# A change to a kernel

A Trainium2 kernel in Tile. Each change is traced through the code before it is run; then its result is given, and at the end why.

## The inputs

From the reference program:

~~~python
D_MODEL = 1024
BATCH = 1
SEQ = 1024
DEPTH = 2
N_MIXERS = 4
ROPE_THETA = 500000.0
Q_BLOCK = 128
LN_EPS = 1e-5
RMS_EPS = 1e-6
MAX_POS_OFFSET = 4096
DIFF_HEADS = 8
DIFF_HEAD_DIM = 64
FOX_HEADS = 16
FOX_HEAD_DIM = 64
MLA_HEADS = 16
MLA_NOPE = 64
MLA_ROPE = 32
MLA_V = 64
MLA_Q_RANK = 384
MLA_KV_RANK = 256
MOBA_HEADS = 16
MOBA_HEAD_DIM = 64
MOBA_BLOCK = 256
MOBA_TOPK = 3
MOBA_Q_CHUNK = 32
PARTIAL_ROT = 64 // 4
D_FF = 2816
CONV_WIDTH = 3
DEEPNORM_ALPHA = (2 * DEPTH) ** 0.25
DEEPNORM_BETA = (8 * DEPTH) ** -0.25
kernel_name = 'hybrid_interleaved_diff_fox_mla_moba_convffn'
~~~

The reference program's inputs, by name, type and shape:

~~~text
x: float32 [1, 1024, 1024]
positions: int32 [1, 1024]
diff_w_qkv: float32 [1, 1024, 3072]
diff_lambda_q1: float32 [1, 64]
diff_lambda_k1: float32 [1, 64]
diff_lambda_q2: float32 [1, 64]
diff_lambda_k2: float32 [1, 64]
diff_subln_g: float32 [1, 128]
diff_w_o: float32 [1, 1024, 1024]
fox_w_in: float32 [1, 1024, 3088]
fox_b_f: float32 [1, 16]
fox_w_o: float32 [1, 1024, 1024]
mla_w_down: float32 [0, 1024, 672]
mla_q_norm_g: float32 [0, 384]
mla_kv_norm_g: float32 [0, 256]
mla_w_uq: float32 [0, 384, 1536]
mla_w_ukv: float32 [0, 256, 2048]
mla_w_o: float32 [0, 1024, 1024]
moba_w_qkv: float32 [0, 1024, 3072]
moba_w_o: float32 [0, 1024, 1024]
ffn_w_in: float32 [2, 1024, 5632]
ffn_conv_w: float32 [2, 3, 2816]
ffn_conv_b: float32 [2, 2816]
ffn_w_out: float32 [2, 2816, 1024]
ln1_g: float32 [2, 1024]
ln1_b: float32 [2, 1024]
ln2_g: float32 [2, 1024]
ln2_b: float32 [2, 1024]
~~~

## The kernel

This version passes the check below. Parts that the changes do not touch are left out, as marked.

~~~python
import math
from contextlib import ExitStack
from itertools import chain
from functools import partial
import numpy as np
import concourse.bass as bass
from concourse import mybir
F32 = mybir.dt.float32
F32R = mybir.dt.float32r
BF16 = mybir.dt.bfloat16
I32 = mybir.dt.int32
AF = mybir.ActivationFunctionType
ALU = mybir.AluOpType
AX = mybir.AxisListType
PSUM = bass.MemoryType.PSUM
DRAM = bass.MemoryType.DRAM
P = 128
S = 1024
D = 1024
KT = D // P
NP = 8
FF = 2816
NF = FF // P
DH = 64
ALPHA = math.sqrt(2.0)
LN_EPS = 1e-5
RMS_EPS = 1e-6
LAM_INIT = 0.2
BIG = 3.0e38
ROPE_THETA = 500000.0
# ... lines 31 to 38 stand in the diff
LAG, VLAG, W_C = 1, 0, (6, 6)
FL = 1
TR = ((0, 1), (2, 3, 4), (5, 6, 7), ())
PIN = 1
PSF, PSN, PN17 = (0,), 3, 0
PN1, PN2, PN3 = 256, 0, 256
PF = (0, 0, 0, 0)
S2, S3 = 1, 1
# ... lines 47 to 53 stand in the diff
        self.tc, self.nc = tc, tc.nc
        self.i, self.out = ins, out
        pool = lambda **k: ctx.enter_context(tc.tile_pool(**k))
        self.cp = pool(name="const", bufs=1)
        self.xp = pool(name="act", bufs=16)
        self.wp = pool(name="wgt", bufs=3)
        self.qp = pool(name="qkv", bufs=7)
        self.tp = pool(name="tmp", bufs=4)
        self.pp = pool(name="prob", bufs=5)
        self.tt = pool(name="probT", bufs=3)
        self.lp = pool(name="bcast", bufs=2)
        self.sp = pool(name="small", bufs=8)
        self.ps = pool(name="psS", bufs=2, space=PSUM)
        self.pm = pool(name="psM", bufs=4, space=PSUM)
        self.dr = pool(name="scr", bufs=1, space=DRAM)
        self.nid, self.late = 0, None
    def nm(self, s):
        self.nid += 1
        return f"{s}_{self.nid}"
    def small(self, w=1, tag="sm", bufs=8):
        return self.sp.tile([P, w], F32, tag=f"{tag}{w}", name=self.nm(tag), bufs=bufs)
    def tmp(self, dt=F32, pool=None, tag="t", **k):
        return (pool or self.tp).tile([P, 1024], dt, tag=tag, name=self.nm(tag), **k)
    def split(self, hi, lo, src, scale=None, pin=False):
        nc = self.nc
        i = nc.scalar.activation(hi, src, AF.Copy, scale=1.0 if scale is None else scale)
        if pin:
            self.tc.keep_in_program_order(i)
        if scale is None:
            nc.vector.tensor_tensor(lo, src, hi.bitcast(F32), op=ALU.subtract)
        else:
            nc.vector.scalar_tensor_tensor(
                lo, src, scale, hi.bitcast(F32), op0=ALU.mult, op1=ALU.subtract)
    def mm3(self, out, wh, wl, xh, xl, start, stop, onto=False):
        mm = partial(self.nc.tensor.matmul, skip_group_check=onto)
        mm(out, wh, xh, start=start, stop=False)
        mm(out, wh, xl, start=False, stop=False)
        mm(out, wl, xh, start=False, stop=stop)
    def weight(self, src):
        return self.cut(self.fetch(src))
    def fetch(self, src):
        st = self.wp.tile([P, 1024], F32, tag="wst", name=self.nm("wst"), bufs=2)
        self.nc.sync.dma_start(st, src)
        return st
    def cut(self, st, alt=None, pin=False):
        if alt:
            wh, wl = alt
        else:
            wh = self.wp.tile([P, 1024], F32R, tag="wh", name=self.nm("wh"))
            wl = self.wp.tile([P, 1024], F32R, tag="wl", name=self.nm("wl"))
        self.split(wh, wl, st, pin=pin)
        return wh, wl
    def consts(self):
        nc, cp, i = self.nc, self.cp, self.i
        self.ident = cp.tile([P, P], F32, name="ident")
        nc.sync.dma_start(self.ident, i["ident"])
        mask = self.tp.tile([P, 512], F32, tag="sq", name=self.nm("sp"), bufs=1)[:, :P]
        nc.sync.dma_start(mask, i["mask"])
        self.mask = cp.tile([P, S], BF16, name="mask")
        nc.gpsimd.memset(self.mask[:, :S - P], 0.0)
        nc.vector.tensor_scalar(self.mask[:, S - P:], mask, -1.0, None, op0=ALU.mult)
        self.qz = [[cp.tile([P, P], F32R, name=f"qz{h}{b}") for b in range(2)] for h in range(2)]
        for h in range(2):
            for t in self.qz[h]:
                nc.gpsimd.memset(t[64 - 64 * h:128 - 64 * h, :].bitcast(F32), 0.0)
        self.nz = [0, 0]
        self.ones = cp.tile([P, P], F32R, name="ones")
# ... lines 121 to 242 left out
    def step(self):
        next(self.fill, None)
        self.pulse()
    def pulse(self):
        for e in self.queue:
            e[0] -= 1
        due = [e for e in self.queue if e[0] <= 0]
        self.queue = [e for e in self.queue if e[0] > 0]
        for e in due:
            e[1]()
    def ahead(self, i):
        if i < len(self.slabs):
            self.stage[i] = self.fetch(self.slabs[i])
    def ready(self, i, pin=False):
        if i in self.stage:
            self.w[i] = self.cut(self.stage.pop(i), pin=pin)
    def first_loads(self):
        nc = self.nc
        st = [self.wp.tile([P, 1024], F32, tag="wst", name=self.nm("wst"), bufs=2) for _ in range(2)]
        for s in range(2):
            self.w[s] = [self.wp.tile([P, 1024], F32R, tag=t, name=self.nm(t)) for t in ("wh", "wl")]
        for n in range(2):
            for s in range(2):
                ns = slice(n * 512, n * 512 + 512)
                nc.sync.dma_start(st[s][:, ns], self.slabs[s][:, ns])
                self.split(*[t[:, ns] for t in self.w[s]], st[s][:, ns])
                self.load_x(0, (4 * n + 2 * s,))
        self.rope_tables()
        for n in range(2):
            self.raw[4 + 2 * n, 1] = self.tmp(pool=self.wp, tag="wst", bufs=2)
        self.load_x(1)
    def first_pair_rotary(self, t):
        H, lo, hi = KT // 2, slice(0, 512), slice(512, 1024)
        dst = [self.tmp() for s in range(2)]
        self.xh, self.xl = {}, {}
        with self.tc.tile_critical(no_gpsimd_drain=True):
            self.nc.scalar.preload_act_table_set("trig_and_small")
        self.rope_angles()
        pt = lambda: self.tmp(pool=self.tt, tag="pt")
        self.raw = {(0, 0): pt(), (2, 0): self.tmp(pool=self.pp, tag="p"), (0, 1): pt(), (2, 1): pt()}
        self.first_loads()
        self.consts()
        self.rt = self.lp.tile([P, 1024], F32, tag="lg", name="rt")
        self.lam()
        pool = self.nc.gpsimd.dma_start
        sync = lambda *a: self.tc.keep_in_program_order(self.nc.sync.dma_start(*a))
        x, wv, B = self.i["xT"], self.i["wv0"], {}
        tiles = [self.qp.tile([P, 1024], F32, tag="q1", name=self.nm("vw")) for _ in range(7)] + [self.tmp()]
        pick = lambda kt, c: [self.raw[kt + n, c][:, ns] for n in (0, 2) for ns in (lo, hi)]
        s1, s2, s3 = pick(4, 1), pick(0, 0), pick(0, 1)
        c12 = [self.tmp(pool=self.pp, tag="p") for _ in range(4)]
        hold = t[5:7] + [self.tp.tile([P, 1024], F32R, tag="of", name=self.nm("vs"), bufs=1)]
        def weights(c):
            for r, ns in ((1, lo), (2, hi)):
                for k in range(H):
                    B[r, c, k] = tiles[4 * c - 4 + k][:, ns]
                    sync(B[r, c, k], wv[r * H - H + k][:, c * 512 - 512:c * 512])
        weights(1)
        weights(2)
        for n in (0, 2):
            a11, a21, a22 = self.raw[n, 0], self.raw[n, 1], self.raw[4 + n, 1]
            for d, y, z in ((a22, a21, a22), (a21, a21, a11), (a11, a11, a22)):
                self.nc.vector.tensor_tensor(d, y, z, op=ALU.add)
        steps = self.value_steps(0, B, (s1, s2, s3), lambda k: pool(s2[k], x[:, H + k, lo], accum_op=ALU.add),
                                 c12, hold)
        r = {"t": self.rt}
        for c in range(2):
# ... lines 310 to 315 stand in the diff
        for c in range(2):
            for j in range(2):
                self.after(V_ROT[c] - V_GA, self.gather, dst, r, c, j)
            self.after(V_ROT[c], self.turn, dst, r, c)
            for j in range(2):
                self.after(V_CUT[c], self.halves, dst, t, c, j)
        steps.run(4)
        steps.drains()
        steps.run(-4)
        self.ahead(2)
        steps.run(-2)
        self.load_values(0, 0, t)
        self.ahead(3)
        self.ready(2)
        steps.run(-1)
        self.ready(3)
        steps.run()
    def project_rotary(self, p, t):
        dst, r, i = [None] * 2, {"t": self.rt}, 2 * p
        for n, (s, c) in enumerate(((0, 0), (1, 0), (0, 1), (1, 1))):
            if n % 2:
                self.ahead(i + 2 + n // 2)
                self.after(5, self.ready, i + 2 + n // 2, True)
            if p == NP - 1 and n > 1:
                self.out_ahead(0, n - 2)
            ps = self.mbank()
            yield from self.dense_steps(ps, *self.w[i + s], c)
            if c == 0:
                dst[s] = self.tmp()
            self.after(D_EV, self.result, 0, p, s, c, ps, dst[s], t)
            self.after(D_EV + (5 if n == 0 else 1), self.gather, dst, r, c, s)
            if s == 1:
                self.after(D_ROT[c], self.turn, dst, r, c)
                for j in range(2):
                    self.after(D_CUT[c][j], self.halves, dst, t, c, j)
            if c:
                del self.w[i + s]
    def first_pair(self, l, t):
        H, lo, hi = KT // 2, slice(0, 512), slice(512, 1024)
        nc = self.nc
        sync, pool = nc.sync.dma_start, nc.gpsimd.dma_start
        for i in range(2):
            self.w[i] = self.weight(self.slabs[i])
        B, wv = {}, self.i["wv1"]
        def weights(c, tiles):
            for k in range(H):
                for r, ns in ((1, lo), (2, hi)):
                    B[r, c, k] = tiles[k][:, ns]
            for r in (1, 2):
                for k in range(H):
                    sync(B[r, c, k], wv[r * H - H + k][:, c * 512 - 512:c * 512])
        (s1, s2, s3), c12 = ([], [], []), []
        hold = t[5:7] + [self.tp.tile([P, 1024], F32R, tag="of", name=self.nm("vs"), bufs=1)]
        def add(d, kt, c):
            for x in (self.xh, self.xl):
                pool(d, x[kt, c].bitcast(F32), accum_op=ALU.add)
        steps = self.value_steps(l, B, (s1, s2, s3), lambda k: add(s2[k], H + k, 0), c12, hold)
        weights(1, [self.qp.tile([P, 1024], F32, tag="q0", name=self.nm("vw")) for _ in range(H)])
        for k in range(H):
            y = self.tmp(pool=self.wp, tag="wst", bufs=2) if k < 2 else self.tmp(pool=self.tt, tag="pt")
            s1.append(y[:, lo])
            s3.append(y[:, hi])
        for k in range(H):
            sync(s1[k], self.xh[k, 0].bitcast(F32))
            pool(s1[k], self.xl[k, 0].bitcast(F32), accum_op=ALU.add)
        def project(c):
            for s in range(2):
# ... lines 383 to 391 left out
        for n in range(H):
            steps.run(n + 1)
# ... lines 394 to 401 left out
        steps.drains()
# ... lines 403 to 406 left out
        steps.run(-4)
        self.ahead(2)
        steps.run(-2)
        self.load_values(l, 0, t)
        self.ahead(3)
        tb = self.forget_base()
        self.ready(2)
        steps.run(-1)
        self.forget_sums(t, tb)
        self.ready(3)
        steps.run()
    def value_steps(self, l, B, sums, fourth, c12, hold):
# ... lines 419 to 422 left out
        self.vv = [self.dr.tile([NP, P, KT, P], F32, name=f"vv{l}{f}") for f in range(2)]
# ... lines 424 to 429 left out
        def make(m, k):
            nonlocal n_s
            if m == 5:
                sub(B[1, 1, k], B[1, 1, k], B[1, 2, k])
            elif m == 6:
                neg(B[1, 1, k], B[1, 1, k], B[2, 2, k])
            elif m == 7:
                sub(B[1, 2, k], B[2, 2, k], B[1, 2, k])
            elif m == 4:
                neg(B[2, 1, k], B[1, 1, k], B[2, 1, k])
            w = B[{1: (1, 1), 2: (2, 1), 5: (1, 1), 6: (1, 1), 7: (1, 2), 3: (2, 2), 4: (2, 1)}[m] + (k,)]
            if m in plain:
                kt, c = plain[m]
                x = self.xh[kt + k, c], self.xl[kt + k, c]
            else:
                t = self.qtile(1 - l) if m == 3 and k in (1, 2) else hold[2 if m == 3 else n_s % len(hold)]
                n_s += 1
                x = t[:, lo], t[:, hi]
                self.split(*x, {5: s1, 7: s3, 6: s2, 3: s2}[m][k], pin=True)
                if m == 6:
                    fourth(k)
            self.flip = not self.flip
            bt = self.wp.tile([P, 1024], F32R, tag="wh" if self.flip else "wl", name=self.nm("wo"))
            self.split(bt[:, lo], bt[:, hi], w, pin=True)
            ops[m, k] = x, bt
        def product(m, ks):
            more = m in onto
            if ks[0] == 0:
                if more:
                    banks[m] = banks[onto[m]]
                elif m == 1:
# ... lines 461 to 464 left out
            for j in range(4):
                js = slice(j * P, j * P + P)
                for k in ks:
# ... lines 468 to 471 left out
                if ks[-1] == H - 1 and m != 1 and j:
                    drain(m, j - 1)
            for k in ks:
# ... lines 475 to 484 left out
        def drain(m, j):
# ... lines 486 to 488 left out
            elif m == 5:
                nc.scalar.copy(t[:, hi], b)
            elif m == 2:
# ... lines 492 to 496 left out
            elif m == 4:
                parts(1, 0, j, b, -1.0, self.qtile(1 - l) if j > 1 else None)
            elif m == 3:
# ... lines 500 to 505 left out
        return Steps([(1, (k,)) for k in range(H)] + [
            (m, ks) for ms in ((2,), (5, 6), (7,), (4,), (3,)) for ks in ((0,), (1,), (2, 3)) for m in ms],
            make, product, drain, len(hold))
# ... lines 509 to 511 left out
    def project(self, l, p, t):
        i = 2 * p
        for n, (s, c) in enumerate([(s, c) for s in range(2) for c in range(2)]):
            if n % 2:
                self.ahead(i + 2 + n // 2)
            else:
                self.after(W_CUT, self.ready, i + 1 + n // 2, True)
            if s and p == NP - 1:
# ... lines 520 to 522 left out
            self.after(D_EV, self.result, l, p, s, c, ps, None, t)
            if c:
                del self.w[i + s]
    def result(self, l, p, s, c, ps, dst, t, pin=False):
# ... lines 527 to 531 left out
        elif s == 0:
# ... lines 533 to 563 left out
    def scores(self, l, q, kd, kl, h, qt):
# ... lines 565 to 572 left out
        for ks in (slice(0, min(edge, ln)), slice(edge, ln)):
            if ks.start < ln:
                nc.tensor.matmul(sb[:, ks], q[:, qt * P:qt * P + P], kd[:, ks], start=True, stop=False)
                nc.tensor.matmul(sb[:, ks], qz[rows], kl[rows, ks], start=False, stop=True)
# ... lines 577 to 580 left out
    def diff_jobs(self, p, t):
        jobs = []
        for g, n in ((0, 4), (4, 4)) if p < NP - 2 else ((0, 4), (4, 2), (6, 2)) if p < NP - 1 else PAIRS:
            pts, a = [], []
            for qt in range(g, g + n):
                pr = {}
                jobs += [(qt, partial(self.diff_scores, t, qt, j, pr, pts, p == NP - 1, a if n - g == 4 else None))
# ... lines 588 to 595 left out
    def diff_scores(self, t, qt, j, pr, pts, last, a):
# ... lines 597 to 602 left out
        elif j == 0:
            pt = self.tmp(pool=self.pp, tag="p")
        elif qt < 4 and not qt % 2:
# ... lines 606 to 625 left out
    def diff_values(self, of, ob, g, n):
# ... lines 627 to 648 left out
        while not done:
# ... lines 650 to 659 left out
        nc.vector.scalar_tensor_tensor(osl, osl, self.gsub, rd, op0=ALU.mult, op1=ALU.mult)
        nc.vector.scalar_tensor_tensor(sq, ms, P * RMS_EPS, sq, op0=ALU.add, op1=ALU.mult)
        nc.vector.scalar_tensor_tensor(osl, sq, -3.0 * P, osl, op0=ALU.add, op1=ALU.mult)
    def otile(self):
        return self.tp.tile([P, 1024], F32, tag="of", name=self.nm("of"), bufs=1)
    def gate_logits(self, c):
        nc = self.nc
        if c == 0:
            st = self.tmp()[:, :P]
            nc.sync.dma_start(st, self.i["wf"])
            w = self.tmp(F32R, pool=self.pp, tag="p")
            self.wf = w[:, :P], w[:, P:2 * P]
            for t in self.qz[0] + self.qz[1]:
                nc.gpsimd.memset(t[64:66, :].bitcast(F32), 1.0)
            self.split(*self.wf, st)
            self.bf = self.cp.tile([16, 1], F32, name="bf")
            nc.sync.dma_start(self.bf, self.i["bf"])
            self.z = self.tmp()
            self.zd = self.dr.tile([16, 1024], F32, name="zd")
        ps = self.mbank()
        for kt in range(KT):
            ws = slice(16 * kt, 16 * kt + 16)
            self.mm3(ps[:16], self.wf[0][:, ws], self.wf[1][:, ws], self.xh[kt, c], self.xl[kt, c],
                     kt == 0, kt == KT - 1)
        nc.vector.tensor_scalar(self.z[:16, c * 512:c * 512 + 512], ps[:16], self.bf, None, op0=ALU.add)
    def gate_rows(self):
        nc = self.nc
        nc.sync.dma_start(self.zd, self.z[:16])
        w = self.tmp(pool=self.pp, tag="p")
        z, e, u, l, c = [w[:, j * P:j * P + P] for j in range(5)]
        self.chl = w[:, 5 * P:7 * P].bitcast(F32R)
        self.tri = w[:, 7 * P:]
        nc.sync.dma_start(self.tri, self.i["tri"])
        nc.sync.dma_start(z, self.zd.rearrange("h (b t) -> (h b) t", t=P))
        return z, e, u, l, c
    def forget_gates(self, z, e, u, l, c):
        nc = self.nc
        nc.vector.scalar_tensor_tensor(u, z, -1.0, z, op0=ALU.mult, op1=ALU.max)
        nc.scalar.activation(e, u, AF.Exp, scale=-1.0)
        nc.vector.tensor_scalar(u, e, 2.0, None, op0=ALU.add)
        nc.vector.reciprocal(u, u)
        nc.vector.tensor_tensor(e, e, u, op=ALU.mult)
        nc.vector.tensor_tensor(u, e, e, op=ALU.mult)
        nc.vector.tensor_scalar(l, u, 1.0 / 17, None, op0=ALU.mult)
        for k in (15, 13, 11, 9, 7, 5, 3, 1):
            nc.vector.scalar_tensor_tensor(l, l, 1.0 / k, u if k > 1 else e, op0=ALU.add, op1=ALU.mult)
        nc.vector.tensor_scalar(z, z, 0.0, None, op0=ALU.min)
        nc.vector.scalar_tensor_tensor(l, l, -2.0, z, op0=ALU.mult, op1=ALU.add)
        nc.vector.tensor_tensor_scan(c, self.ones.bitcast(F32), l, 0.0, op0=ALU.mult, op1=ALU.add)
        self.c = c
    def forget_base(self):
        nc, c = self.nc, self.c
        tb = self.sbank()
        nc.tensor.matmul(tb[:, 0:1], self.tri, c[:, P - 1:P], start=True, stop=True)
        nc.vector.tensor_scalar(c, c, tb[:, 0:1], None, op0=ALU.add)
        return tb[:, 512:]
    def forget_sums(self, t, tc):
        nc, c = self.nc, self.c
        hl = self.chl[:, :P], self.chl[:, P:]
        self.split(*hl, c)
        self.cd = self.dr.tile([2, 16, 1024], F32, name="cd")
        for j in range(2):
            nc.sync.dma_start(self.cd[j].rearrange("h (b t) -> (h b) t", t=P), hl[j].bitcast(F32))
        self.sum_rows(0, t, slice(0, 1024))
        nc.tensor.transpose(tc[:, :P], c, self.ident)
        self.cq = self.cp.tile([P, 16, 8], F32, name="cq")
        nc.vector.tensor_copy(self.cq.rearrange("p a b -> p (a b)"), tc[:, :P])
    def fox_jobs(self, p, t):
        jobs = []
        for h, g, n in [(h, g, 4) for h in range(2) for g in (0, 4)] if p < NP - 1 else \
                [(h, g, n) for g, n in PAIRS for h in range(2)]:
            pts, a = [], []
            jobs += [(qt, partial(self.fox_scores, p, h, t, qt, pts, a if n - g == 4 and qt < 3 else None))
                     for qt in range(g, g + n)]
            jobs[-1] += (Values(self, 1, p, g, n, pts, t, h),)
        return jobs
    def fox_scores(self, p, h, t, qt, pts, a):
        nc = self.nc
        cq = self.cq[:, 2 * p + h, qt:qt + 1]
        sb, ln, mn = self.scores(1, t[h], t[2 + h], t[4 + 3 * h], h, qt)
        lsum = self.small(tag="ls")
        nc.vector.scalar_tensor_tensor(mn, mn, cq, cq, op0=ALU.subtract, op1=ALU.add)
        yield
        pt = self.packed(a, qt) if a is not None else self.tmp() if qt % 4 == 3 else self.tmp(pool=self.pp, tag="p")
        nc.scalar.activation(pt[:, :ln], sb[:, :ln], AF.Exp, bias=mn, scale=-1.0, accum_out=lsum)
        yield
        rs = self.small(tag="rs")
        nc.vector.reciprocal(rs, lsum)
        if h:
            nc.vector.tensor_scalar(pt[:, :ln], pt[:, :ln], rs, None, op0=ALU.mult)
        else:
            nc.scalar.activation(pt[:, :ln], pt[:, :ln], AF.Copy, scale=rs)
        pts.append(pt)
        yield
    def fox_values(self, of, ob, g, n, h):
        r, w = 64 * h, n * P
        osl = of[r:r + 64, g * P:g * P + w]
        self.nc.scalar.copy(osl, ob[64 - r:128 - r, :w])
        yield
        self.nc.vector.tensor_tensor(osl, ob[r:r + 64, :w], osl, op=ALU.add)
    def attention(self, l):
        nc = self.nc
        self.od = self.dr.tile([NP, P, 1024], F32, name=f"od{l}")
        tiles = lambda p: [self.qtile((p + l) % 2) for _ in range(7)] + \
            ([self.lp.tile([P, 1024], F32R, tag="lg", name=self.nm("kb"))] if l else [])
        self.wo = NP * 2
        self.slabs = [self.i[f"w{l}"][s * NP + p] for p in range(NP) for s in range(2)]
        self.slabs += [self.i[f"wo{l}"][k] for k in range(8)]
        self.w, self.stage, self.queue = {}, {}, []
        self.of = None
        if l == 1:
            self.gate_logits(0)
        cur = tiles(0)
        self.first_pair(l, cur) if l else self.first_pair_rotary(cur)
        live, values = [], []
        tl = [[] for _ in range(NP)]
        early = chain(*[self.project_rotary(p, tl[p]) for p in range(1, NP)])
        for p in range(NP):
            nxt = None
            if p < NP - 1:
                nxt = tiles(p + 1)
                if l == 0:
                    tl[p + 1] += nxt
                    self.fill, n = early, 32 + SHIFT * ((p == 0) - (p == NP - 2))
                else:
                    self.fill, n = self.project(l, p + 1, nxt), 32
                self.after(D_VAL, self.load_values, l, p + 1, nxt)
            else:
                self.fill, n = self.out_early(l), 64
            jobs = (self.diff_jobs if l == 0 else self.fox_jobs)(p, cur)
            done = 0
            if l == 1 and p == 0:
                for done in range(1, EARLY + 1):
                    self.step()
            total, acc, base = sum(j[0] + 1 + W_C[l] for j in jobs) - (W_V * 10 if l == 0 else 0), 0, done
            def steps(goal):
                nonlocal done
                while done < min(goal - 0.5, n):
                    self.step()
                    done += 1
            for job in jobs:
                live, values = self.tick(live, values, job)
                w = job[0] + 1 + W_C[l] - (W_V * self.coming(values) if l == 0 else 0)
                acc += w
                goal = base + (n - base) * acc / total
                steps(done + (goal - done) * FRAC)
                values = self.tock(values)
                steps(goal)
            while done < n:
                self.step()
                done += 1
            if l or p > NP - 3:
                next(self.fill, None)
            cur = nxt
        self.fill, n = self.out_late(l), 12
        while live or values:
            live, values = self.tick(live, values, None)
            values = self.tock(values)
            for _ in range(min(n, T_ST)):
                self.step()
                n -= 1
            if n == 0:
                self.pulse()
        for _ in range(n):
            self.step()
        self.load_o(7, self.of)
        for _ in self.fill:
            self.pulse()
    def tick(self, live, values, job):
        ready = []
        if job is not None:
            g = job[1]()
            next(g)
            live = live + [[g, 0, job[2] if len(job) > 2 else None]]
        for v in values:
            v.products()
        for v in values:
            v.evacuate()
        keep = []
        for e in live:
            e[1] += 1
            if e[1] == 1 + LAG:
                next(e[0])
            elif e[1] == 2 + LAG:
                next(e[0])
            if e[1] == 2 + LAG + VLAG:
                if e[2] is not None:
                    ready.append(e[2])
            else:
                keep.append(e)
        return keep, values + ready
    def coming(self, values):
# ... lines 852 to 858 stand in the diff
            v.finish()
        return [v for v in values if not v.over]
    def accumulate(self, acc, ps, alpha):
        if alpha is None:
            self.nc.vector.tensor_tensor(acc, ps, acc, op=ALU.add)
        else:
            self.nc.vector.scalar_tensor_tensor(acc, acc, alpha, ps, op0=ALU.mult, op1=ALU.add)
    def fetch_o(self, l, k):
        t = self.tmp()
        self.nc.sync.dma_start(t, self.od[k])
        self.og[k] = t
    def load_o(self, k, src=None, cs=(0, 1)):
        src = self.og[k] if src is None else src
        for c in cs:
            self.oh[k, c], self.ol[k, c] = self.xtile("xh"), self.xtile("xl")
            self.split(self.oh[k, c], self.ol[k, c], src[:, c * 512:c * 512 + 512])
    def o_lhs(self, k, tt):
        ts = slice(tt % 4 * P, tt % 4 * P + P)
        return self.oh[k, tt // 4][:, ts], self.ol[k, tt // 4][:, ts]
    def load_acc(self, tt):
        a = self.qp.tile([P, 1024], F32, tag=f"q{self.own}", name=self.nm("acc")) if tt < 7 else \
            self.tmp(pool=self.pp, tag="p")
        self.nc.sync.dma_start(a, self.resid[tt])
        self.acc.append(a)
    def accumulate(self, tt, n, ps, alpha, norm=None):
        a = self.acc[tt][:, n * 512:n * 512 + 512]
        self.nc.vector.scalar_tensor_tensor(
            a, a, alpha, ps, op0=ALU.mult, op1=ALU.add,
            **({} if norm is None else {"accum_out": norm.sums[:, tt, n:n + 1]}))
    def out_mm(self, ps, k, tt, n, first, last):
        wh, wl = self.w[self.wo + k]
        ns = slice(n * 512, n * 512 + 512)
        self.mm3(ps, *self.o_lhs(k, tt), wh[:, ns], wl[:, ns], k == first, k == last)
    def out_ahead(self, l, c):
        if c == 0:
            self.oh, self.ol, self.og = {}, {}, {}
            self.fetch_o(l, 0)
            self.after(8, self.load_o, 0, None, (0,))
        else:
            self.after(6, self.ready, self.wo + 1, True)
            self.after(3, self.load_o, 0, None, (1,))
            self.after(4, self.fetch_o, l, 1)
            self.after(8, self.load_o, 1)
    def out_early(self, l):
        self.ahead(self.wo + 2)
        self.acc = []
        for tt in range(8):
            if tt < 2:
                self.load_acc(tt)
            else:
                self.after(4 * tt - 6, self.load_acc, tt)
        self.after(8, self.ready, self.wo + 2, True)
        for k, n in ((2, 6), (3, 12), (4, 34), (5, 40), (6, 46)):
            self.after(n, self.fetch_o, l, k)
            self.after(n + 4, self.load_o, k)
        self.after(18, self.ahead, self.wo + 3)
        for g in range(2):
            if g == 1:
                self.ready(self.wo + 3)
                self.ahead(self.wo + 4)
                self.after(8, self.ready, self.wo + 4, True)
                self.after(20, self.ahead, self.wo + 5)
                self.after(21, self.ahead, self.wo + 6)
            ks, ts = (2 * g, 2 * g + 1), [(tt, n) for tt in range(8) for n in range(2)]
            end = 0 if g else 14
            for j, (tt, n) in enumerate(ts):
                if j == end:
                    two = [self.mbank() for _ in range(2)]
                    for k in ks:
                        for (t, m), ps in zip(ts[j:j + 2], two):
                            self.out_mm(ps, k, t, m, *ks)
# ... lines 930 to 932 left out
                elif j != end + 1:
                    ps = self.mbank()
                    for k in ks:
                        self.out_mm(ps, k, tt, n, *ks)
# ... lines 937 to 941 left out
    def out_late(self, l):
        norm = Norm(self, self.acc, "ln1", l)
        self.w[self.wo + 6] = self.cut(self.stage.pop(self.wo + 6), [self.qtile(1 - self.own) for _ in range(2)])
        self.ahead(self.wo + 7)
# ... lines 946 to 966 left out
        for tt in range(2, 8):
# ... lines 968 to 971 left out
            if tt == 6:
                self.after(4, ff.make, 2)
# ... lines 974 to 1039 left out
    def up_operand(self, g, u, m):
# ... lines 1041 to 1044 left out
        elif m == 6:
            tt(g[:, lo], u[:, lo], g[:, lo], op=ALU.subtract)
        elif m == 3:
            tt(u[:, lo], g[:, hi], g[:, lo], op=ALU.subtract)
        elif m == 7:
# ... lines 1050 to 1055 left out
    def up_steps(self, l, acc):
# ... lines 1057 to 1059 left out
        seq = [(0, 1), (1, 1), (0, 2), (1, 2), (2, 1), (2, 2)]
        seq += [(f, m) for m in (5, 6, 3, 7, 4) for f in (0, 1)]
        seq += [(2, 5), (2, 6), (2, 3), (2, 7), (3, 1), (2, 4)]
        seq += [(f, m) for f in range(3, NF) for m in (1, 5, 6, 3, 7, 2, 4) if (f, m) != (3, 1)]
        onto = {6: 1, 7: 1, 4: 1, 3: 5}
        def make(f, m):
            d = st.setdefault(f, {})
            if m == 1:
                d["wg"] = self.tmp(pool=self.tt, tag="pt") if f == 2 else \
                    self.wp.tile([P, 1024], F32, tag="wst", name=self.nm("wg"), bufs=2)
                nc.sync.dma_start(d["wg"], self.i["wi"][l, f])
            elif m == 5:
                d["wu"] = self.tmp()
                nc.sync.dma_start(d["wu"], self.i["wi"][l, NF + f])
            d[m, "w"] = self.up_operand(d["wg"], d.get("wu"), m)
        def product(f, m):
# ... lines 1076 to 1080 left out
            elif f < 3 and (m == 1 or (f, m) == (2, 2)):
# ... lines 1082 to 1092 left out
        def take(f, m):
# ... lines 1094 to 1099 left out
            elif m == 5:
# ... lines 1101 to 1106 left out
        def takes(f, m):
# ... lines 1108 to 1112 left out
            elif (f, m) == (2, 5):
# ... lines 1114 to 1116 left out
            elif f == 2 and m in (6, 3):
                self.gated(l, m == 3, st.pop(m == 3))
        return [([partial(make, *x)], partial(product, *x), partial(takes, *x)) for x in seq]
# ... lines 1120 to 1139 left out
    def down_steps(self, l):
        nc = self.nc
        H = NF // 2
# ... lines 1143 to 1147 left out
        seq = [m for ms in passes for m in ms]
        first = {outs[m]: m for m in reversed(seq)}
        last = {outs[m]: m for m in seq}
        at = {}
# ... lines 1152 to 1168 left out
        def load_b(n, k):
            def tile(narrow):
                return self.wp.tile([P, 1024], F32, tag="wst", name=self.nm("wb"), bufs=2) if narrow else \
# ... lines 1172 to 1184 left out
            elif n == 1:
# ... lines 1186 to 1217 left out
        def make(m, k):
            nonlocal n_a
            self.flip = not self.flip
            bt = self.wp.tile([P, 1024], F32R, tag="wh" if self.flip else "wl", name=self.nm("wo"))
            j = n_a % 6
            n_a += 1
            at = self.qtile(1 - self.own) if j == 0 else \
                self.tp.tile([P, 1024], F32R, tag="of", name=self.nm("oa"), bufs=1) if j == 1 else \
                self.pp.tile([P, 1024], F32R, tag="p", name=self.nm("oa"))
            ops[m, k] = at, bt
            for t, src in zip((at, bt), sides(m, k)):
                self.split(t[:, lo], t[:, hi], src)
        banks = {}
        def product(m, ks):
            more = m in onto
            if ks[0] == 0:
                if more:
                    banks[m] = banks[onto[m]]
                elif m == 1:
# ... lines 1237 to 1240 left out
            for j in range(4):
                js = slice(j * P, j * P + P)
                jl = slice(512 + j * P, 512 + j * P + P)
                for k in ks:
# ... lines 1245 to 1250 left out
                if ks[-1] == H - 1 and (j or m == 4):
                    drain(m, j if m == 4 else j - 1)
                if m == 4 and ks[-1] == H - 1 and l == 0:
                    self.transposes(acc, 0, TR[j])
            for k in ks:
                del ops[m, k]
        def drain(m, j):
            r, c = outs[m]
            t = acc[4 * r + j][:, c * 512:c * 512 + 512]
            nc.vector.scalar_tensor_tensor(
                t, t, ALPHA if first[r, c] == m else 1.0, banks[m][j], op0=ALU.mult, op1=ALU.add,
                **({"accum_out": self.norm2.sums[:, 4 * r + j, c:c + 1]} if last[r, c] == m else {}))
            if m == 4:
                st.append(self.norm2.stats(4 + j))
                self.norm2.root(st[-1])
                if j:
                    self.norm2.apply(st[-2], 3 + j)
                if j == 3:
                    self.norm2.apply(st[-1], 7)
            elif m == 2:
                if j == 0:
                    st.append(self.norm2.tiles(0, 4))
                self.norm2.stats(j, st[0])
        st = []
        LEAD, G = 10, 2
        steps, start = [], 0
        for n, ms in enumerate(passes):
            g = G4 if n == 3 else G
            groups = [(k,) for k in range(H - g)] + [tuple(range(H - g, H))]
            for ks in groups:
                for m in ms:
                    steps.append(([partial(make, m, k) for k in ks], partial(product, m, ks),
                                  partial(drain, m, 3) if ks[-1] == H - 1 and m != 4 else None))
            for k in range(H):
                i = start + min(len(ms) * k, len(ms) * len(groups) - 1) - (LEAD if n < 3 else 8)
                when(i, load_b, n, k)
                if n < 2:
                    when(i, load_a, k, *((11, 21, 22), (12,))[n])
            start = len(steps)
        def load_acc(tt):
            t = self.qp.tile([P, 1024], F32, tag=f"q{self.own}", name=self.nm("acc")) if tt < 7 else \
                self.tmp(pool=self.pp, tag="p")
            nc.sync.dma_start(t, self.hs[tt])
            acc.append(t)
            self.acc = acc
        for tt in range(8):
            when(-4 if tt < 4 else 1 + tt, load_acc, tt)
        def norm():
            self.norm2 = Norm(self, acc, "ln2", l)
        when(6, norm)
        m6 = len(steps) - (H + 1 - G4)
        when(m6 + S2, lambda: self.norm2.root(st[0]))
        for tt in range(4):
            when(m6 + S2 + S3 + tt // 2, lambda tt=tt: self.norm2.apply(st[0], tt))
        if l == 0:
            self.xh, self.xl = {}, {}
        return steps, at
    def run(self):
        dram = lambda n, k: self.dr.tile([k, P, 1024], F32, name=n)
        self.hd, self.hs = dram("hd", 8), dram("hs", 8)
        self.ad = [self.dr.tile([P, 1024], F32, name=f"ad{f}") for f in range(NF)]
        self.t1, self.t2 = [[self.dr.tile([P, 512], F32, name=f"{n}_{k}") for k in range(NF // 2)]
                            for n in ("ta", "tb")]
        self.resid = self.i["x"].rearrange("(t p) d -> t p d", p=P)
        for l in range(2):
            self.own = (NP + l) % 2
            self.attention(l)
            self.ff.run()
            self.resid = self.hd
class Values:
    def __init__(self, k, l, p, g, n, pts, t, h=None):
        self.k, self.l, self.p, self.g, self.n, self.pts, self.h = k, l, p, g, n, pts, h
        self.v = t[5 + h:6 + h] if l else t[5:7]
        self.tb, self.hl, self.ob, self.end, self.over = [], [], None, None, False
        self.turns, w = [], 512
        for kt in range(g + n):
            q0 = max(0, kt - g)
            m = (n - q0) * P
            if w + m > 512:
                self.turns.append([])
# ... lines 1331 to 1336 stand in the diff
            self.turn_one(self.turns.pop(0))
            m += 1
        return m
    def turn_one(self, parts):
        k, nc = self.k, self.k.nc
        tb = k.mbank()
        w = 0
        for kt, col, q0, n in parts:
            for q in range(q0, self.n):
                nc.tensor.transpose(tb[:, w:w + P], self.pts[q][:, kt * P:kt * P + P], k.ident)
                w += P
        self.tb.append((tb, w, parts))
    def evacuate(self):
        k = self.k
        for tb, w, parts in self.tb:
            hl = k.tt.tile([P, 1024], F32R, tag="pt", name=k.nm("pt"))
            k.split(hl[:, :w], hl[:, 512:512 + w], tb[:, :w])
            self.hl.append((hl, parts))
        self.tb = []
    def products(self):
        k, mm = self.k, self.k.nc.tensor.matmul
        if self.hl and self.ob is None:
            self.ob = k.mbank()
        for hl, parts in self.hl:
            for kt, col, q0, n in parts:
                o, vs = self.ob[:, q0 * P:self.n * P], slice(kt * P, kt * P + P)
                h, l = hl[:, col:col + n], hl[:, 512 + col:512 + col + n]
                first, last = kt == 0, kt == self.g + self.n - 1
                if self.l == 0:
                    k.mm3(o, self.v[0][:, vs], self.v[1][:, vs], h, l, first, last)
                else:
                    mm(o, self.v[0][:, vs], h, start=first, stop=False)
                    mm(o, self.v[0][:, vs], l, start=False, stop=last)
                if last:
                    end = (k.of_tile(), self.ob, self.g, self.n)
                    self.end = k.diff_values(*end) if self.l == 0 else k.fox_values(*end, self.h)
        self.hl = []
    def finish(self):
        if self.end is not None and next(self.end, True):
            self.over = True
            if self.p < NP - 1 and self.h != 0:
                self.k.after(2, self.store)
    def store(self):
        qs = slice(self.g * P, (self.g + self.n) * P)
        self.k.nc.sync.dma_start(self.k.od[self.p][:, qs], self.k.of[:, qs])
class Steps:
    def __init__(self, seq, make, product, drain, ahead):
        self.seq, self.make, self.product, self.drain, self.ahead = seq, make, product, drain, ahead
        self.makes, self.first, self.last = [], [], None
        for m, ks in seq:
            self.first.append(len(self.makes))
            self.makes += [(m, k) for k in ks]
        self.made = self.done = 0
# ... lines 1390 to 1401 stand in the diff
            if self.last is not None:
                self.drain(self.last, 3)
            self.last = m if len(ks) > 1 and m != 1 else None
            if self.last in (6, 7) or self.done == len(self.seq):
                self.drain(self.last, 3)
                self.last = None
class Ffn:
    def __init__(self, k, up, down, at):
        self.k, self.steps, self.at, self.up = k, up + down, at, len(up)
        self.makes, self.first, self.made = [], [], 0
        for mk, _, _ in self.steps:
            self.first.append(len(self.makes))
            self.makes += mk
    def make(self, n):
        while self.made < min(len(self.makes), n):
            self.made += 1
            self.makes[self.made - 1]()
    def run(self):
        self.k.x_second()
        last = None
        for i, (_, run, after) in enumerate(self.steps):
            for fn in self.at.get(i - self.up, ()):
                fn()
            self.make(self.first[i] + (AHEAD if i else 2))
            if i > self.up:
                self.k.late, last = last, None
            run()
            if last is not None:
                last()
            last = after
        if last is not None:
            last()
class Norm:
    def __init__(self, k, acc, which, l):
        self.k, self.acc, self.which, self.l = k, acc, which, l
        nc = k.nc
        self.sums = k.sp.tile([P, 8, 2], F32, tag="sums", name=k.nm("sums"), bufs=2)
        self.g, self.b = [k.lp.tile([P, 1024], F32, tag="lg", name=k.nm("lg")) for _ in range(2)]
        nc.sync.dma_start(self.g, k.i[f"{which}_g"][l:l + 1].broadcast_to([P, 1024]))
        nc.sync.dma_start(self.b, k.i[f"{which}_b"][l:l + 1].broadcast_to([P, 1024]))
        if which == "ln1":
            k.after(8, self.halve)
        else:
            self.halve()
        self.final = which == "ln2" and l == 1
    def halve(self):
        self.k.tc.keep_in_program_order(
            self.k.nc.scalar.activation(self.g, self.g, AF.Copy, scale=-0.5))
    def norm(self, tt):
        st = self.stats(tt)
        self.root(st)
        self.apply(st, tt)
    def tiles(self, t0, n=1):
        k = self.k
        return (t0, [k.small(tag="nm") for _ in range(n)],
                *[k.small(n, f"n{j}", 4 if n == 1 else 1) for j in range(3)])
    def stats(self, tt, st=None):
        k, nc = self.k, self.k.nc
        st = self.tiles(tt) if st is None else st
        j = tt - st[0]
        nm, v = st[1][j], st[2][:, j:j + 1]
        nc.vector.tensor_scalar(nm, self.sums[:, tt, 0:1], self.sums[:, tt, 1:2], -1.0 / D,
                                op0=ALU.add, op1=ALU.mult)
        junk = k.tp.tile([P, 1024], BF16, tag="sq", name=k.nm("junk"), bufs=1)
        nc.scalar.activation(junk, self.acc[tt], AF.Square, bias=nm, accum_out=v)
        return st
    def root(self, st):
# ... lines 1469 to 1502 left out
def _layout(inputs):
# ... lines 1504 to 1507 left out
    cols = (np.arange(NP)[:, None] * P + pair[None, :]).reshape(-1)
# ... lines 1509 to 1562 left out
~~~

## The check

Each version is built for the chip and then run in the instruction-level simulator with its race detector on. The run must end, and the outputs must be finite and agree with the reference within bounds. A version can fail by a data race, a semaphore race, a deadlock, NaN or inf, wrong values, a read of memory that it has not written, or a refusal by the build. The simulator fills memory that was never written with NaN and refuses most reads of bytes that still belong to an earlier tile. Tile gives a tile its slot at its first write; tiles of one tag take their slots in the order in which the code first writes them, while other ready work may be reordered; a deadlock over slots is found when the kernel is built.

## Change 1, to the kernel above

~~~diff
--- before.py
+++ after.py
@@ -31,8 +31,8 @@
 PAIRS = [(g, 2) for g in range(0, 8, 2)]
 AHEAD = 6
 EARLY = 2
-D_EV, D_ROT, D_CUT = 1, (7, 7), ((11, 11), (11, 11))
-V_ROT, V_GA, V_CUT = (20, 42), 19, (31, 54)
+D_EV, D_ROT, D_CUT = 1, (7, 5), ((11, 11), (8, 8))
+V_ROT, V_GA, V_CUT = (20, 42), 19, (31, 72)
 SHIFT = 4
 W_CUT = 3
 D_VAL = 10
@@ -47,7 +47,7 @@
 M7, G4 = 15, 5
 T_ST, N_R, N_A = 2, 4, 6
 X0_A, X0_B, X1 = 1, 2.5, 14
-W_V, FRAC = 1, 0
+W_V, FRAC = 0, 0
 POOL_SUMS = (1, 2, 5, 6, 7)
 class Trunk:
     def __init__(self, ctx, tc, ins, out):
@@ -310,6 +310,8 @@
             ps = [self.mbank() for _ in range(2)]
             for _ in zip(*[self.dense_steps(ps[s], *self.w[s], c) for s in range(2)]):
                 pass
+            if c:
+                steps.prepare(2)
             for s in range(2):
                 self.result(0, 0, s, c, ps[s], dst[s], t, True)
         self.lam_exp()
@@ -852,7 +854,7 @@
         n = sum(len(v.turns) for v in values)
         return min(n, 1 if values and values[0].l == 0 else 2)
     def tock(self, values):
-        n = 1 if values and values[0].l == 0 else 2
+        n = values[0].rate() if values else 0
         for v in values:
             n -= v.turn(n)
         for v in values:
@@ -1331,6 +1333,8 @@
                 w = 0
             self.turns[-1].append((kt, w, q0, m))
             w += m
+    def rate(self):
+        return 1 if self.l == 0 or self.n == 4 and len(self.turns) < 5 else 2
     def turn(self, n):
         m = 0
         while m < n and self.turns:
@@ -1390,12 +1394,25 @@
     def drains(self):
         for j in range(4):
             self.drain(1, j)
+    def prepare(self, n):
+        while self.made < n:
+            self.make(*self.makes[self.made])
+            self.made += 1
+    def free(self, n, i):
+        m, k = self.makes[n]
+        old = [self.makes[n - 6]]
+        if m in (5, 6, 7):
+            summed = [e for e in self.makes[:n] if e[0] in (5, 6, 7)]
+            old += summed[-3:-2]
+        elif m == 3:
+            old += [(7, 3), (3, 0)] if k == 3 else [(7, 3)] if k == 0 else []
+        return all(any(e[0] == j and e[1] in ks for j, ks in self.seq[:i]) for e in old)
     def run(self, n=0):
         while self.done < (n if n > 0 else len(self.seq) + n):
             i = self.done
-            while self.made < min(len(self.makes), self.first[i] + self.ahead):
-                self.make(*self.makes[self.made])
-                self.made += 1
+            self.prepare(min(len(self.makes), self.first[i] + self.ahead))
+            while i > 3 and self.made < len(self.makes) and self.free(self.made, i):
+                self.prepare(self.made + 1)
             m, ks = self.seq[i]
             self.product(m, ks)
             self.done += 1
~~~

### Trace

1. The hunks.
- `D_ROT` (7,7)→(7,5), `D_CUT[1]` (11,11)→(8,8): `turn` and `halves` for c=1 in `project_rotary` are emitted earlier. They touch `dst` (tag t), `self.rt` (tag lg) and the q tiles.
- `V_CUT[1]` 54→72: `halves` for c=1 of the first pair is emitted later.
- `W_V` 1→0: pacing of fill steps over the jobs in layer 0.
- `steps.prepare(2)`: makes (1,0) and (1,1) move before `self.result` for c=1. Tags wh, wl, tiles `B[1,1,0..1]`.
- `tock` and `rate`: PSUM transposes per tick in layer 1 (pool psM, 4 banks; tag pt, 3 slots).
- `prepare`, `free`, `run`: more makes ahead of products. Tags wh and wl (3 slots each), `hold` (3 tiles), qtile.

2. The make list. `seq` has 19 entries: i0..3 are (1,k); i4..6 are m=2 with (0),(1),(2,3); i7 (5,0), i8 (6,0), i9 (5,1), i10 (6,1), i11 (5,(2,3)), i12 (6,(2,3)); i13..15 m=7; i16..18 m=4; i19..21 m=3. That count gives 22 entries, not 19: 4+3+6+3+3+3 = 22. Makes: n0..3 m=1; n4..7 m=2; n8 (5,0), n9 (6,0), n10 (5,1), n11 (6,1), n12 (5,2), n13 (5,3), n14 (6,2), n15 (6,3); n16..19 m=7; n20..23 m=4; n24..27 m=3. `first` is 0..6, 8,9,10,11,12,14, 16,17,18, 20,21,22, 24,25,26. `ahead` is 3.

3. The `bt` ring. `"wh" if self.flip else "wl"` alternates over two tags of 3 slots, so make n takes the slot of make n−6, provided no other wh/wl tile lies between. `free` requires the product of `makes[n-6]` in `seq[:i]`. At i=4 the old rule gives made=7; n7 needs n1, n8 needs n2, n9 needs n3, all done; n10 needs (2,0), which is i4 itself, so the loop stops at made=10. At i=5, n10 passes. At i=6, n11 needs (2,1), done. At i=7, n12 needs (2,2), done. The earlier holder's product always precedes in PE order, so value-step tiles alone form no cycle.

4. Are `hold` tiles overwritten before they are read? These are reused in place, so emission order decides the values. `n_s` counts non-plain makes; the `plain` table is left out, but the dict `{5,7,6,3}` leaves 1, 2, 4 plain. Makes n8..n19 use hold[0,1,2,0,...]. `summed[-3:-2]` is the make three back, the same tile. For n8 and n9 the list is shorter than 3: `[][-3:-2]` is empty, and a list of 1 or 2 also gives an empty slice. n11 needs (5,0), i7, so it is not freed at i=6, correcting step 3; it passes at i=8. n12 needs (6,0): i=9. n13 needs (5,1): i=10. n14 needs (6,1): i=11. n15 needs (5,2): i=12. n16 needs (5,3): i=12. n17 needs (6,2): i=13. n18 needs (6,3): i=13. n19 needs (7,0): i=14. hold[2] was last used by n19 (n_s=11), (7,3); (3,0) and (3,3) write hold[2], and `free` lists (7,3) and (3,0) for them. Each overwrite follows the reader.

5. In-place updates of `B` and `s2`. They are read only by makes (`split(bt..., w)`, `split(*x, s2[k])`), and the make order is unchanged: (5,k), (6,k), (7,k), (4,k) keep their sequence, and `fourth(k)` still precedes (3,k). Values stay the same.

6. Does a make precede the write of its source? In `first_pair_rotary`, s1, s2, s3 are summed and `weights` are issued before `value_steps`. In `first_pair`, the new loop needs `i > 3`, first reached in `steps.run(-4)`. The fills of s2, s3 and `weights(2)` stand in lines left out. Make (2,k) reads `B[2,1,k]` from `weights(1)`. The first run past i=3 reached all of m=5,6,7 without a break already, so anything printed between calls is what matters.

7. Interleaving with `ready` and `load_values`. `run(-4)` ends after i=17. At i=16 the old rule gives 23; n23 needs (7,1), done; n24 needs (7,2),(7,3), done at i=15; n25 needs (7,3), done; n26 needs (4,0), i16 itself. At i=17 n26 passes; n27 needs (3,0), not done. made=27, against 24 before. `run(-2)` covers i=18,19: n27 stays blocked, and the old rule at i=19 gives 27, the same as before. `load_values(…, t)` refills t[5:7] = hold[0,1], last read by i14/i15 products. `ready(2)` then allocates one wh and one wl with n25, n26 live, as in the old order. At i=20, `first+3` = 28 makes n27 by the old rule, after product (3,0) at i19. From `load_values` onward the order matches the passing one.

8. The qtile for (3,1), (3,2) now comes at i=16,17 rather than 18,19. In layer 0, tag q1 has 7 slots, filled by the `vw` tiles holding B: tiles[0..3] (c=1), tiles[4..6] (c=2). A new q1 tile needs a released one. tiles[k] is last read by make (4,k), n20..23, all before n25; tiles[4] by (3,0). `parts(..., self.qtile(1 - l) if j > 1)` in drain 4 takes two more, now after n25 and n26, during i=18 and i=19. Four new tiles against at least four freed slots: no cycle. Layer 1 holds 4 q0 tiles plus left-out ones; c=1 tiles free likewise.

9. `prepare(2)`. `self.w[0]`, `self.w[1]` hold 2 wh and 2 wl slots; the two makes take one wh and one wl, the third slot of each. They read `B[1,1,k]`, DMA-written earlier. The new ScalarE copies are pinned before the pinned `result`; they need only DMAs and free slots, so ScalarE does not stall on later work.

10. `V_CUT[1]`=72 counts pulses, presumably one per mm group in left-out `product` lines: 28 makes × 4 = 112 groups. The c=1 halves write t's q/k tiles at columns 512 up, first read by jobs with qt≥4 or none earlier than `steps.run()` ends. `dst` holds tag t slots longer: dst[0], dst[1], tiles[7] is 3 of 4, as before. The pulse count is not printed.

11. `D_ROT[1]`=5, `D_CUT[1]`=8. Delays for n=3: `result` 1, `gather` 2, `turn` 5, `halves` 8; the order holds. For s=0, c=1 the gather came one group earlier. `self.rt` is used by turn c=0 at 7 after n=1, two groups before. With `W_V`=0, `total` and `acc` both drop the term, so the last goal is still n. Pairs 1 to 6 finish SHIFT=4 steps early and their cuts land 4 pulses into their own jobs, earlier than before (7); the c=1 columns are read from qt=4, after weight 2·(7+8+9+10) = 68 of 168, about 13 steps.

12. `rate`. Layer 0 gives 1, as before. Layer 1 with n=4: g=0 has parts 512,384,256,128, so turns [0],[1],[2],[3]→ the 256 and 128 share one: 3 turns, rate 1. g=4 has 4+3 = 7 turns: 2,2 (7→5→3), then 1. A group lasts 4 ticks; g=0 needs 3, g=4 needs 5 plus its end, 8 per 8 ticks. `n -= v.turn(n)` keeps the total at most 2, so fewer banks and pt tiles are live per tick. Probability tiles (p, 5 slots; t) live slightly longer: the g=4 group's last turn slips one tick, while the following g=0 group uses `packed` tiles (`n - g == 4`), whose lines are left out. A finished `values[0]` with no turns gives rate 1, so progress continues. The store `after(2, self.store)` slips by a tick or two against `fetch_o`, scheduled a pair later.

13. Weighing. No printed line gives a certain fault. The riskiest new access is the early overwrite of `hold` tiles, closed by `old += summed[-3:-2]` and the (7,3),(3,0) terms. The open risk is a slot cycle on tags p, t or q from the slower rate and earlier qtiles, which rests partly on left-out lines. A pass is forecast.

Verdict before the run: it passes the check (chance of passing: 62 in 100).

### Result

The version deadlocked.

~~~text
DeadlockException: Deadlock detected!
Tile wst_2734_14710 (needed by I-14711, InstDMACopy from kernel.py::96) is waiting for a slot of tag 'wst' of pool 'wgt' (bufs=2); all of that tag's slots are held by wst_2605_14174, wst_2673_14446.
Tile p_2626_14268 (needed by I-14269, InstActivation from kernel.py::746) is waiting for a slot of tag 'p' of pool 'prob' (bufs=5); all of that tag's slots are held by p_2558_13970, p_2565_14000, p_2581_14067, p_2612_14206, p_2619_14237.
Tile s_2636_14292 (needed by I-14293, InstMatmult from kernel.py::577) is waiting for a slot of tag 's' of pool 'psS' (bufs=2); all of that tag's slots are held by s_2614_14220, s_2621_14251.
If the tiles on a line above must be live at the same time, raise bufs= for their tag or give some of them another tag.
  line 1575, in kernel: with tile.TileContext(nc) as tc:
~~~

## Trying a fix

Tag `p` has five slots. The name numbers suggest, likely, two of the previous g=4 group (2558, 2565), the packed tile (2581) and two of the next g=4 group (2612, 2619), with 2626 its third. The `wst` and `s` waits are likely behind it. `tock` asks only `values[0].rate()`. That group stays listed for three ticks after its last turn, and its empty `turns` gives rate 1, so a new group with seven turns gets 1. From the second g=4 group on, every tick gets one turn: ten turns are needed per eight ticks. That group, ready at tick 12, has five turns after tick 17. Its second and third tiles still need turns six and seven when tick 18 asks for the third tile of the next g=4 group. A repair can let any waiting group raise the rate. `tock` is the place; `rate` can stay.

~~~diff
--- before.py
+++ after.py
@@ -855,5 +855,5 @@
         return min(n, 1 if values and values[0].l == 0 else 2)
     def tock(self, values):
-        n = values[0].rate() if values else 0
+        n = max((v.rate() for v in values), default=0)
         for v in values:
             n -= v.turn(n)
~~~

A g=4 group now takes 2, 2, 1, 1, 1 turns and the next g=0 group 1, 1, 1: ten in eight ticks, with no growing lag. Five turns are done two ticks after readiness, so `p` stays below five in the steady pattern. Last-pair groups have n=2 and keep rate 2, as in the passing kernel. The risks are the later end of a group against `store`, which keeps about 2.9 pulses for its two, and hidden faults in the moved cuts. Chance of passing: 77 in 100.

The patched version passed the check.

The run confirms that the deadlock came from the rate taken from the head of `values`, and that one line cures it; the patched version was not run on a chip. The rest of the change is kept: `rate` still slows a group of four once fewer than five turns remain. No order is added. The reading of the held tiles and of the `wst` and `s` waits rests partly on left-out lines. The hunks of the change passed together; none was tested alone.

## Why change 1 failed

The rule is one of arrival against drain. Layer 1 brings ten turns every eight ticks, and a `p` tile is free only after the last transpose that reads it. The old `tock` allowed two turns in each tick whatever stood at the head, sixteen against ten, so finished groups in the list did no harm. At one turn per tick the backlog grows by two every eight ticks, and the five slots of `p` run out.

On a chip. The build stops while the instructions are being ordered, so no program exists and nothing reaches a chip.

On a chip. The build stops while the instructions are being ordered, so no program exists and nothing reaches a chip.

The trace in hindsight. Step 12 went wrong at "A finished `values[0]` with no turns gives rate 1, so progress continues." It saw the finished head but asked only whether turns go on, not at what rate. Its count for g=4, 2, 2, then 1, assumed that each group sets its own rate from its first tock.

The printed `tick`, `evacuate`, `products`, `finish` and `return [v for v in values if not v.over]` show how long a finished group stays. Running four groups by hand shows rate 2 used by the first group with seven turns and by no later one in the pairs before the last.

"The g=4 group's last turn slips one tick" is therefore false of the failing version, where the slip grows; it is true of the patched version. The slip of "a tick or two" in the store fails for the same reason.

Step 8 has a small slip without effect: the old rule made (3,1) and (3,2) both at i=19, not at 18 and 19. Step 13 named a cycle on tag p from the slower rate, but put it down partly to left-out lines, while the deciding count was printed.

To carry over. When a change makes the drain rate of a software pipeline depend on the head of a list, check how long finished entries stay at the head, and run several periods by hand. Compare work arriving with work drained per period against the slots of the tag that the drain frees.
